# A change to a kernel

A Trainium2 kernel in raw Bass. Each change is traced through the code before it is run; then its result is given, and at the end why.

## The inputs

From the reference program:

~~~python
D_MODEL = 2048
BATCH = 1
SEQ = 256
DEPTH = 1
DEC_BATCH = 8
DEC_SEQ = 1
PAST_LEN = 2048
PAGE_SIZE = 128
N_QK_HEADS = 16
N_V_HEADS = 32
HEAD_K = 128
HEAD_V = 128
KEY_DIM = N_QK_HEADS * HEAD_K
VAL_DIM = N_V_HEADS * HEAD_V
QKV_DIM = 2 * KEY_DIM + VAL_DIM
QKV_CONV = 4
CHUNK = 64
SC_DIM = D_MODEL
SC_CONV = 3
D_FF = ((8 * D_MODEL // 3 + 255) // 256) * 256
PLE_DIM = 256
EPS = 1e-6
IN_SIZES = (KEY_DIM, KEY_DIM, VAL_DIM, VAL_DIM, N_V_HEADS, N_V_HEADS,
            SC_DIM, SC_DIM, SC_DIM, D_MODEL, D_MODEL)
IN_DIM = sum(IN_SIZES)
IN_SPLITS = tuple(int(s) for s in np.cumsum(IN_SIZES)[:-1])
kernel_name = "hybrid_gdn_shortconv_decode_step"
_drawn_inputs = setup_inputs
def setup_inputs(seed: int = 0) -> dict:
    key = jax.random.key(seed)
    ks = jax.random.split(key, 32)
    f32 = jnp.float32
    def nrm(k, shape, scale):
        return jax.random.normal(k, shape, f32) * scale
    def gain(k, shape):
        return 1.0 + 0.02 * jax.random.normal(k, shape, f32)
    return {
        "x_prompt": nrm(ks[0], (BATCH, SEQ, D_MODEL), 1.0),
        "x_sample": nrm(ks[1], (DEC_BATCH, DEC_SEQ, D_MODEL), 1.0),
        "state_gdn": nrm(ks[2], (DEPTH, DEC_BATCH, N_V_HEADS, HEAD_K, HEAD_V), 0.05),
        "state_qkv_conv": nrm(ks[3], (DEPTH, DEC_BATCH, QKV_CONV - 1, QKV_DIM), 1.0),
        "state_short_conv": nrm(ks[4], (DEPTH, DEC_BATCH, SC_CONV - 1, SC_DIM), 1.0),
        "p_prompt": nrm(ks[5], (DEPTH, BATCH, SEQ, PLE_DIM), 1.0),
        "p_sample": nrm(ks[6], (DEPTH, DEC_BATCH, DEC_SEQ, PLE_DIM), 1.0),
        "attn_norm": gain(ks[7], (DEPTH, D_MODEL)),
        "w_in": nrm(ks[8], (DEPTH, D_MODEL, IN_DIM), D_MODEL ** -0.5),
        "qkv_conv_w": nrm(ks[9], (DEPTH, QKV_CONV, QKV_DIM), QKV_CONV ** -0.5),
        "a_log": jnp.log(jax.random.uniform(ks[10], (DEPTH, N_V_HEADS), f32, 1.0, 16.0)),
        "dt_bias": nrm(ks[11], (DEPTH, N_V_HEADS), 0.1),
        "gdn_norm": gain(ks[12], (DEPTH, HEAD_V)),
        "w_gdn_out": nrm(ks[13], (DEPTH, VAL_DIM, D_MODEL), VAL_DIM ** -0.5),
        "sconv_w": nrm(ks[14], (DEPTH, SC_CONV, SC_DIM), SC_CONV ** -0.5),
        "w_sconv_out": nrm(ks[15], (DEPTH, SC_DIM, D_MODEL), SC_DIM ** -0.5),
        "w_o": nrm(ks[16], (DEPTH, D_MODEL, D_MODEL), D_MODEL ** -0.5),
        "ffn_norm": gain(ks[17], (DEPTH, D_MODEL)),
        "w_ffn_gate": nrm(ks[18], (DEPTH, D_MODEL, D_FF), D_MODEL ** -0.5),
        "w_ffn_up": nrm(ks[19], (DEPTH, D_MODEL, D_FF), D_MODEL ** -0.5),
        "w_ffn_down": nrm(ks[20], (DEPTH, D_FF, D_MODEL), D_FF ** -0.5),
        "ple_norm": gain(ks[21], (DEPTH, D_MODEL)),
        "w_ple_gate": nrm(ks[22], (DEPTH, D_MODEL, D_MODEL), D_MODEL ** -0.5),
        "w_ple_proj": nrm(ks[23], (DEPTH, PLE_DIM, D_MODEL), PLE_DIM ** -0.5),
        "final_norm": gain(ks[24], (D_MODEL,)),
    }
def setup_inputs(seed=0):
    import zlib
    import numpy as np
    out = dict(_drawn_inputs(seed))
    spreads = {}
    factors = {'gdn_norm': 8.0, 'ffn_norm': 4.616, 'ple_norm': 8.0, 'final_norm': 2.832}
    for name, (base, spread) in spreads.items():
        noise = np.random.default_rng([zlib.crc32(name.encode()), seed]).standard_normal(out[name].shape)
        drawn = base * np.exp(spread * noise) if base else spread * noise
        out[name] = __import__('jax').numpy.asarray(drawn.astype(out[name].dtype))
    for name, factor in factors.items():
        out[name] = (out[name] * factor).astype(out[name].dtype)
    return out
~~~

## The kernel

This version passes the check below. Parts that the changes do not touch are left out, as marked.

~~~python
from contextlib import ExitStack
import concourse.bass as bass
from concourse import mybir
F32 = mybir.dt.float32
F32R = mybir.dt.float32r
I8 = mybir.dt.int8
ALU = mybir.AluOpType
ACT = mybir.ActivationFunctionType
ds = bass.ds
P = 128
COLS = 256
KT = 4
# ... lines 13 to 22 left out
        self.sem, self.k = sem, 0
# ... lines 24 to 30 left out
    def __init__(self, rows, col, kts, rhs, tiles=2, kind="", arg=0, kt0=0, xready=None):
        self.rows, self.col, self.kts, self.rhs, self.tiles = rows, col, kts, rhs, tiles
        self.kind, self.arg, self.kt0, self.xready = kind, arg, kt0, xready
class Phase:
    def __init__(self, name, iters, pairs):
        self.name, self.iters, self.pairs = name, iters, pairs
        self.pieces = sum(len(q.kts) for q in pairs)
        assert iters == 1 or (self.pieces % RAW == 0 and len(pairs) % 2 == 0), name
def trunk(nc, I, O):
    D = I["w_in"].shape[1]
    T = I["x_prompt"].shape[1]
    NB = I["x_sample"].shape[0]
    N = T + NB
    DTL = D // P
# ... lines 45 to 52 left out
    PD = I["w_ple_proj"].shape[1]
# ... lines 54 to 58 left out
    NPB = DTL // 2
    QSCALE = float(P) ** -0.5
    BLK = T // P
# ... lines 62 to 83 left out
    ident = new("ident", [P, P])
# ... lines 85 to 110 left out
    S = new("S", [P, 4, P])
# ... lines 112 to 156 left out
    pp = at("pp", [P, DTL, N], F32, regT + 4 * DTL * N)
# ... lines 158 to 164 left out
    ssum = at("ssum", [P, BLK + 1, NPB], F32, regS + 17408 + 2112)
    rs = at("rs", [P, BLK + 1], F32, regS + 17408 + 2112 + 128)
    junk = at("junk", [P, BLK + 1, 2 * COLS], F32, regS + 17408 + 2112 + 256)
    assert regS + 17408 + 2112 + 256 + 8 * COLS * (BLK + 1) <= end
    gain = at("gain", [P, D], F32, regO)
    prow = at("prow", [P, BLK + 1, PD], F32, regS)
    phi = at("phi", [P, PD // P, N], F32R, regS + 4096)
    plo = at("plo", [P, PD // P, N], F32R, regS + 8192)
    yrow = at("yrow", [P, BLK + 1, D], F32, regO + 4 * DTL * N)
# ... lines 174 to 179 left out
    with ctx:
        bank = [ctx.enter_context(nc.psum_tensor(f"bank{i}", [P, 512], F32)) for i in range(8)]
        def sem(name):
            return ctx.enter_context(nc.semaphore(name))
        raw_loaded = [sem(f"raw_loaded{i}") for i in range(RAW)]
        hi_ready, lo_ready, piece_used = sem("hi_ready"), sem("lo_ready"), sem("piece_used")
        pair_free = [sem("pair_free0"), sem("pair_free1")]
        xhi_ready, xlo_ready = sem("xhi_ready"), sem("xlo_ready")
        sq_ready, sum_ready, mean_ready, rstd_ready = sem("sq_ready"), sem("sum_ready"), sem("mean_ready"), sem("rstd_ready")
# ... lines 189 to 220 left out
        fg_scaled, a_hi, a_ready = sem("fg_scaled"), sem("a_hi"), sem("a_ready")
        p_in, p_turned, pg_scaled, pg_done = sem("p_in"), sem("p_turned"), sem("pg_scaled"), sem("pg_done")
        acc_sq, acc_done, gain_in, ssum_set = sem("acc_sq"), sem("acc_done"), sem("gain_in"), sem("ssum_set")
# ... lines 224 to 230 stand in the diff
        wo = I["w_o"].rearrange("o (k p) n -> p (o k) n", p=P)
        wfg = I["w_ffn_gate"].rearrange("o (k p) n -> p (o k) n", p=P)
        wfu = I["w_ffn_up"].rearrange("o (k p) n -> p (o k) n", p=P)
        wfd = I["w_ffn_down"].rearrange("o (k p) n -> p (o k) n", p=P)
        wpg = I["w_ple_gate"].rearrange("o (k p) n -> p (o k) n", p=P)
        wpp = I["w_ple_proj"].rearrange("o (k p) n -> p (o k) n", p=P)
        X = (xhi, xlo)
        KTS = DTL // KT
        K4 = [KT] * KTS
        XR = {n: i * DTL for i, n in enumerate(("attn", "yb", "o0", "o1", "mix", "ffn"))}
        XR["ple_p"] = 6 * DTL
        XR["ple"] = 6 * DTL + PD // P
        def mk(rows, col, rhs, kind, arg=0, kts=K4, tiles=2, kt0=0, xr=None):
            return Pair(rows, col, kts, rhs, tiles, kind, arg, kt0, xr)
        def qkvpair(kind, gx):
            if kind[0] == "v":
                p = int(kind[1])
                return mk(win, lambda it, f=gx: 2 * KEY + f(it) * 512 + p * COLS, X, "qkv", ("v", p, gx), xr="attn")
            b = {"q": 0, "k": KEY}[kind]
            return mk(win, lambda it, f=gx: (f(it) + b // COLS) * COLS, X, "qkv", (kind, 0, gx), xr="attn")
        def zpair(p, gx):
            return mk(win, lambda it: Z0 + gx(it) * 512 + p * COLS, X, "z", (p, gx), xr="attn")
# ... lines 253 to 255 left out
        const = lambda n: (lambda it: n)
        def layer_pairs(gx):
            return [qkvpair(k, gx) for k in ("k", "q", "v0", "v1")] + [zpair(0, gx), spair("sc", SC0, gx), spair("sh", SH0, gx), zpair(1, gx)]
        phases = [
            Phase("first", 1, [mk(win, lambda it: A0, X, "ab", tiles=1, xr="attn")] + layer_pairs(const(0))),
            *[Phase(f"group{n}", 1, layer_pairs(const(n))) for n in range(1, NG)],
            Phase("last_group", 1, [spair("sb", SB0, const(i)) for i in range(6)]),
            Phase("sb", 1, [spair("sb", SB0, const(i)) for i in range(6, NPB)]),
            Phase("gates", NPB, [spair("gate", GA0, cur), spair("gate", GB0, cur)]),
            Phase("yb0", 1, [mk(wsc, lambda it, n=n: n * COLS, X, "yb", const(n), xr="yb") for n in range(4)]),
            Phase("yb1", 2, [mk(wsc, lambda it, n=n: (2 * it + 4 + n) * COLS, X, "yb", (lambda it, n=n: 2 * it + 4 + n), xr="yb") for n in range(2)]),
            Phase("ya0", 4, [mk(wga, lambda it, n=n: (2 * it + n) * COLS, X, "ya", (lambda it, n=n: 2 * it + n), xr="o0") for n in range(2)]),
            Phase("ya1", 4, [mk(wga, lambda it, n=n: (2 * it + n) * COLS, X, "ya", (lambda it, n=n: 2 * it + n), kt0=DTL, xr="o1") for n in range(2)]),
            Phase("wo", 1, [mk(wo, lambda it, n=n: n * COLS, X, "addh", const(n), xr="mix") for n in range(NPB)]),
# ... lines 270 to 273 left out
        assert sum(down) == HALF
        for half in range(2):
            for part, lo_, n_ in (("r", 0, FP - NB), ("s", FP - NB, NB)):
# ... lines 277 to 279 left out
                phases.append(Phase(name, n_ // 2 if part == "s" else 1, sum([[
                    mk(wfg, lambda it, gx=gx, r=r: (gx(it) + r) * COLS, X, "fg", (ax, half, r), xr="ffn"),
                    mk(wfu, lambda it, gx=gx, r=r: (gx(it) + r) * COLS, X, "fu", (ax, half, r), xr="ffn")]
# ... lines 283 to 290 stand in the diff
            pc += ph.pieces * ph.iters
            qc += len(ph.pairs) * ph.iters
        PIECES = pc
        by = {ph.name: ph for ph in phases}
        def mul(it, n, c):
            return it * n + c
        def walk(eng, work):
            for ph in phases:
# ... lines 299 to 305 left out
        def steps(table, ph, it, j):
            b = j - KTS if ph.name == "first" else j
            out = []
            for which, gr in (("prev", prev_of(ph, it)), ("cur", cur_of(ph, it))):
                if gr is not None:
# ... lines 311 to 315 left out
        MAKES = {"gates": "yb0", "yb1": "ya0", "ya0": "ya1", "ya1": "wo", "wo": "ffn0r", "down1": "pgate"}
        XKEY = {"yb0": "yb", "ya0": "o0", "ya1": "o1", "wo": "mix", "ffn0r": "ffn", "pgate": "ple"}
        GAIN = {"ffn0r": 320, "pgate": 336}
        XSRC = {"yb0": lambda kt: yb[:, kt, :], "ya0": lambda kt: o_all[:, kt, :], "ya1": lambda kt: o_all[:, DTL + kt, :],
                "wo": lambda kt: sgB[:, kt, :], "ffn0r": lambda kt: h[:, kt, :], "pgate": lambda kt: h[:, kt, :]}
        def makes(ph, it, j):
            i = j - (ph.pieces - 3)
# ... lines 323 to 328 stand in the diff
        def freed_all(eng, ph):
            n = ph.q0 + ph.iters * len(ph.pairs) - 1
# ... lines 331 to 342 left out
                    "prev": {0: ("r",), 2: ("e1",), 4: ("u1",), 6: ("s2", "olo"), 9: ("o",)},
                    "first": {6: ("exponents",), 7: ("lt",)}}
# ... lines 345 to 352 stand in the diff
            sp.dma_start(arow[:, :], I["attn_norm"][0].rearrange("(t p) -> t p", p=P)).then_inc(x_in[0], 16)
            for q in range(4):
# ... lines 355 to 358 left out
            def body(ph, it):
                j = 0
                for q in ph.pairs:
                    kt = q.kt0
                    for n in q.kts:
                        p = ph.p0 + j
                        if p >= RAW:
                            sp.wait_ge(lo_ready, mul(it, ph.pieces, p - RAW + 1))
                        sp.dma_start(raw[:, p % RAW, 0:n, :], q.rows[:, kt:kt + n, ds(q.col(it), COLS)]).then_inc(raw_loaded[p % RAW], 16)
                        kt += n
                        j += 1
            for ph in phases:
# ... lines 371 to 373 left out
            for q in range(4):
                c = slice(512 * q, 512 * q + 512)
                for b in (1, 0):
                    sp.wait_ge(y_out[b], q + 1)
                    sp.dma_start(yo[0, b * P:(b + 1) * P, c], yrow[:, b, c]).then_inc(out_stored, 16)
                if q == 1:
                    sp.wait_ge(y_out[BLK], 1)
                    sp.dma_start(O["y_sample"][:, 0, :], yrow[0:NB, BLK, :]).then_inc(out_stored, 16)
# ... lines 382 to 391 left out
        def _(pool):
# ... lines 393 to 429 left out
            def finish(grp):
                pool.wait_ge(sct_staged, grp + 1)
                pool.sem_inc(pool_passed, 1)
                pool.dma_start(O["sc_p"][0, 0, :, ds(grp * COLS, COLS)], stg2[0:2, :, :].rearrange("p a b -> p (a b)")[:, 0:COLS]).then_inc(sct_stored, 16)
                pool.dma_start(O["sc_s"][0, :, 1, ds(grp * COLS, COLS)], stg2[2:10, :, :].rearrange("p a b -> p (a b)")[:, 0:COLS]).then_inc(sct_stored, 16)
# ... lines 435 to 498 left out
            pool.wait_ge(piece_used, 8)
# ... lines 500 to 541 left out
            def squares_in(n):
                for i in range(1, NPB):
                    if n == 0 and i in (3, 5):
                        load(0, 0, (i - 3) // 2)
                    pool.wait_ge(acc_sq, NPB * n + i + 1)
                    pool.wait_ge(acc_done, (NPB - 1) * n + i - 1) if n or i > 1 else None
                    pool.tensor_tensor(acc[:, :, :], acc[:, :, :], et[:, 2 * (i % 2):2 * (i % 2) + 2, :], ALU.add).then_inc(acc_done, 1)
            squares_in(0)
            for c in range(2):
# ... lines 551 to 556 left out
                if c == 0:
                    for s in range(2):
                        pool.wait_ge(piece_used, by["down0"].p0 + 20 + 16 * s)
# ... lines 560 to 563 left out
            pool.memset(ssum[:, :, :], 1.0).then_inc(ssum_set, 1)
            squares_in(1)
            pool.dma_start(gain[:, :], I["final_norm"].partition_broadcast(P)).then_inc(gain_in, 16)
        @block.tensor
        def _(pe):
# ... lines 569 to 576 left out
            def acc_sums(n):
                pe.wait_ge(acc_done, (NPB - 1) * n)
                mm(bank[4][:, 0:N], ones[:, :], acc[:, 0, :], True, False)
                mm(bank[4][:, 0:N], ones[:, :], acc[:, 1, :], False, True).then_inc(sum_ready, 1)
            def turn_out(i):
                freed(pe, by["pgate"], 0, i)
                if i > 0:
                    pe.wait_ge(y_gained, i)
                for b in range(BLK + 1):
# ... lines 586 to 592 stand in the diff
                if t == 0:
# ... lines 594 to 600 stand in the diff
                B = bank
                heads = [slice(i * CH, i * CH + CH) for i in range(4)]
                def apply(out, vec_, c):
# ... lines 604 to 606 left out
                if slot == "kk":
# ... lines 608 to 612 left out
                    for n in range(4):
                        t = slice((n // 2) * CH, (n // 2 + 1) * CH)
                        pe.transpose(B[6][:, n * P:(n + 1) * P], sqk[:, 2 + n % 2, t], ident[:, :])
# ... lines 616 to 717 left out
            def extra(ph, it, j):
# ... lines 719 to 733 left out
                if ph.name == "first" and j == 9:
# ... lines 735 to 738 left out
                    for q in (Gc, prep[0:32, 3, :], prep[0:32, 5, :], prep[0:32, 6, :]):
                        for c in range(NCH):
                            src = q[:, c * CH:(c + 1) * CH]
                            pe.transpose(bank[7][:, n * 32:(n + 1) * 32], src, ident[0:32, 0:32])
# ... lines 743 to 760 left out
                elif ph.name == "yb0" and j == 2:
                    pe.wait_ge(d_ready, 1)
                    for i in range(2):
                        m = pe.transpose(bank[5][:, i * P:(i + 1) * P], so[:, 0, :, :].rearrange("p a b -> p (a b)")[:, i * P:(i + 1) * P], ident[:, :])
# ... lines 765 to 774 stand in the diff
            def turn_vec():
                pe.wait_ge(v_in, 16 * 10)
                pe.wait_ge(h_copied, DTL // 2)
                pe.wait_ge(h_copied_odd, DTL // 2)
                for i in range(3):
                    r = 113 if i == 2 else P
                    m = pe.transpose(bank[5][:, i * P:i * P + r], vrow[0:r, i, :], ident[0:r, 0:r])
                m.then_inc(vec_turned, 1)
            def turn_states(batch):
# ... lines 784 to 789 left out
                for n, u in enumerate(range(5 * batch, min(5 * batch + 5, DTL))):
                    m = pe.transpose(b[:, 96 * n:96 * n + 96], st_rows[:, u, :], ident[0:96, 0:96])
                if batch == 3:
                    for u in range(4):
                        m = pe.transpose(b[:, 96 + 64 * u:160 + 64 * u], sc_rows[:, u, :], ident[0:64, 0:64])
                m.then_inc(st_turned, 1)
# ... lines 796 to 806 stand in the diff
                                sl = (ph.p0 + j + i) % SPLIT
                                for k in range(KT):
                                    kt = KT * i + k
                                    out = bank[2 * par + t][:, 0:N]
# ... lines 811 to 814 left out
                                if t == 1:
                                    m.then_inc(piece_used, 1)
                            if t == 0:
                                m.then_inc(half_done, 1)
                                turn_out(NPB - 2)
                        continue
                    kt, last = 0, sum(q.kts) - 1
                    for m_ in q.kts:
                        if q.rhs[0] is ahi:
                            pe.wait_ge(a_ready, FP * int(q.xready[3:]) + (kt + m_ + 1) // 2)
                        else:
                            pe.wait_ge(xlo_ready, XR[q.xready] + kt + m_)
                        pe.wait_ge(lo_ready, piece(ph, it, j))
# ... lines 828 to 834 stand in the diff
                                m = mm(out, w[1], q.rhs[0][:, kt + k, :], False, kt + k == last)
                        m.then_inc(piece_used, 1)
# ... lines 837 to 839 left out
            def work(when, ph, it):
                if when == "body":
                    return body(ph, it)
                if ph.name == "first":
                    pe.wait_ge(ident_ready, 1)
                    for _ in range(12):
                        mm(bank[7][:, 0:P], ident[:, :], ident[:, :])
                    pe.wait_ge(x_in[0], 16 * (BLK + 2))
                    pe.transpose(bank[7][:, 0:DTL], arow[:, :], ident[0:DTL, 0:DTL]).then_inc(vec_turned, 1)
                    for kt in range(DTL):
# ... lines 850 to 855 left out
                        for b in range(BLK):
                            pe.transpose(bank[kt % 8][:, b * P:(b + 1) * P], xrow[:, b, kt * P:(kt + 1) * P], ident[:, :])
                        pe.transpose(bank[kt % 8][:, T:N], xrow[0:NB, BLK, kt * P:(kt + 1) * P], ident[0:NB, 0:NB]).then_inc(x_turned, 1)
# ... lines 859 to 864 left out
        def _(act):
# ... lines 866 to 877 left out
            def split(n, at_, cnt):
                act.wait_ge(raw_loaded[at_ % RAW], n)
                if at_ >= SPLIT:
                    act.wait_ge(piece_used, cnt - SPLIT)
                act.activation(whi[:, at_ % SPLIT, :, :], raw[:, at_ % RAW, :, :], ACT.Copy).then_inc(hi_ready, 1)
            def split_ahead(ph, it, j):
                at_ = ph.p0 + j + AHEAD
                if ph is phases[-1] and at_ >= PIECES:
                    return
                split(it * (ph.pieces // RAW * 16) + 16 * (at_ // RAW + 1), at_, it * ph.pieces + at_ + 1)
            def acc_square(ph, i):
                n = NORM["ffn0r" if ph.name == "wo" else "pgate"] - 1
                freed(act, ph, 0, i)
                if i > 2:
                    act.wait_ge(acc_done, (NPB - 1) * n + i - 2)
                dst = acc[:, :, :] if i == 0 else et[:, 2 * (i % 2):2 * (i % 2) + 2, :]
                act.activation(dst, h[:, 2 * i:2 * i + 2, :], ACT.Square).then_inc(acc_sq, 1)
            def out_squares(i):
                act.wait_ge(y_turned, i + 1)
# ... lines 897 to 905 stand in the diff
                    freed_all(act, by["sb"])
                elif name == "ya0" and i == 0:
                    act.wait_ge(so_done, 1)
                elif name in ("wo", "ffn0r", "pgate"):
                    n = by[made_by].q0 + 2 * i + 1
                    for m in (n - 1, n):
                        act.wait_ge(pair_free[m % 2], m // 2 + 1)
                if made_by == "down1":
                    act.wait_ge(piece_used, by["down1"].p0)
                else:
                    act.wait_ge(piece_used, by[name].p0 - 3 + i)
                for kt in range(KT * i, KT * i + KT):
                    scale = {"scale": vec[:, GAIN[name] + kt:GAIN[name] + kt + 1]} if name in GAIN else {}
                    act.activation(xhi[:, kt, :], XSRC[name](kt), ACT.Copy, **scale).then_inc(xhi_ready, 1)
            def gdn(slot, gr):
                flat = lambda v: v.rearrange("p c t -> p (c t)")
                if slot == "qsq":
                    act.wait_ge(silu_done, 4 * gr + 2)
                    act.activation(sq_hi[:, 0, :].rearrange("p (b t) -> p b t", b=2), sqk[:, 0:2, 0:T], ACT.Square)
                    act.activation(QK[:, 1, :].rearrange("p (b t) -> p b t", b=2), sqk[:, 0:2, 0:T], ACT.Square).then_inc(g["qsq"], 1)
# ... lines 926 to 938 left out
                elif slot == "kcopy":
                    act.wait_ge(g["kk"], gr + 1)
                    for n in range(4):
                        m = act.activation(Tt[:, 0, n * P:(n + 1) * P], bank[6][:, n * P:(n + 1) * P], ACT.Square,
                                           accum_out=ksum[:, n // 2, n % 2:n % 2 + 1])
                    m.then_inc(g["ksq"], 1)
                    act.activation(kTok[:, :, :, :].rearrange("p a b c -> p (a b c)"), bank[6][:, :], ACT.Copy).then_inc(g["kcopied"], 1)
                elif slot == "ncopy":
                    act.wait_ge(g["nturned"], gr + 1)
                    act.activation(Nn[:, 0, :], bank[5][:, :], ACT.Copy)
                    act.activation(Nn[:, 1, :], bank[6][:, :], ACT.Copy).then_inc(g["ncopied"], 1)
# ... lines 950 to 964 left out
                elif slot in ("t0c", "f0c"):
                    act.wait_ge(g[{"t0c": "t0", "f0c": "pe0"}[slot]], gr + 1)
                    act.activation(cs[:, 0, :], bank[6][:, :], ACT.Copy).then_inc(g[slot], 1)
                elif slot in ("t1c", "f1c"):
                    act.wait_ge(g[{"t1c": "t1", "f1c": "pe1"}[slot]], gr + 1)
                    act.activation(cs[:, 1, :], bank[5][:, :], ACT.Copy).then_inc(g[slot], 1)
                elif slot == "s1c":
                    act.wait_ge(g["s1"], gr + 1)
                    act.wait_ge(rows_left, gr + 1)
                    act.activation(S[:, :, :].rearrange("p a b -> p (a b)"), bank[5][:, :], ACT.Copy).then_inc(g["s1c"], 1)
# ... lines 975 to 979 left out
                elif slot == "osq":
                    act.wait_ge(g["o1"], gr + 1)
                    act.activation(vTok[:, 1, :, :].rearrange("p b c -> p (b c)"), bank[7][:, :], ACT.Copy)
                    act.activation(sq_hi[:, 1, :], bank[7][:, :], ACT.Square)
                    act.activation(PT[:, 1, :], bank[7][:, :], ACT.Square).then_inc(g["osq"], 1)
# ... lines 985 to 991 left out
                elif slot == "sct":
                    act.wait_ge(sct_turned, gr + 2)
                    act.wait_ge(rows_left, gr + 1)
                    act.activation(stg2[0:10, :, :].rearrange("p a b -> p (a b)")[:, 0:COLS], bank[6][0:10, 0:2 * P], ACT.Copy).then_inc(sct_staged, 1)
            def decay_rows():
# ... lines 997 to 1000 left out
                for c in range(NCH):
                    m = act.activation(prep[R, 6, c * CH:(c + 1) * CH], Gc[:, c * CH:(c + 1) * CH], ACT.Exp,
# ... lines 1003 to 1009 stand in the diff
                if q.kind == "ab":
                    freed(act, ph, it, qi)
# ... lines 1012 to 1021 left out
                elif q.kind == "z":
                    p, gx = q.arg
# ... lines 1024 to 1026 left out
                    for t in range(2):
                        m = act.activation(o_all[:, ds(gx(it) * 4 + 2 * p + t, 1), :].rearrange("p a b -> p (a b)"), bk[t][:, 0:N], ACT.Silu)
                    free(m)
                elif q.kind == "qkv":
                    kind, p, gx = q.arg
# ... lines 1032 to 1041 left out
                elif q.kind == "sh":
                    act.wait_ge(sconv_done, q.arg(it) + 1)
                    for t in range(2):
                        row = yb[:, ds(q.arg(it) * 2 + t, 1), :].rearrange("p a b -> p (a b)")
                        act.activation(row[:, 0:T], cacc[:, t, 0:T], ACT.Copy)
                        m = act.activation(row[:, T:N], cacc[:, t, T + 3::4], ACT.Copy)
                    m.then_inc(yb_ready, 1)
                elif q.kind == "gate":
                    dst = (sgA, sgB)[qi]
                    act.wait_ge(gate_scaled, it * 2 + qi + 1)
                    for t in range(2):
                        m = act.activation(dst[:, ds(it * 2 + t, 1), :].rearrange("p a b -> p (a b)"), bk[t][:, 0:N], ACT.Sigmoid)
                    free(m)
                elif q.kind == "fg":
                    ax, half, r = q.arg
                    act.wait_ge(fg_scaled, ax(it) + (half * FP + r + 1))
                    for t in range(2):
                        m = act.activation(et[:, t, :], bk[t][:, 0:N], ACT.Silu)
                    free(m)
                elif q.kind == "fu":
                    ax, half, r = q.arg
                    freed(act, ph, it, qi)
                    for t in range(2):
# ... lines 1065 to 1078 stand in the diff
                elif q.kind == "pg":
                    act.wait_ge(pg_scaled, q.arg(it) + 1)
                    for t in range(2):
                        m = act.activation(et[:, t, :], bk[t][:, 0:N], ACT.Sigmoid)
                    m.then_inc(pg_done, 1)
            def extra(ph, it, j):
# ... lines 1085 to 1089 left out
                if ph.name == "down1" and it * ph.pieces + j == 25:
                    act.wait_ge(p_turned, 1)
                    for k in range(PD // P):
                        act.activation(phi[:, k, :], bank[5 + k][:, 0:N], ACT.Copy).then_inc(xhi_ready, 1)
                if ph.name == "first" and j == 6:
                    decay_rows()
                for b in ((j - 5,) if j in (5, 6) else (2, 3) if j == 7 else ()) if ph.name == "first" else ():
                    nu = min(5, DTL - 5 * b)
                    act.wait_ge(st_turned, b + 1)
                    m = act.activation(cst[:, :, :].rearrange("p (q u) r -> p q u r", q=4)[:, :, 5 * b:5 * b + nu, :],
                                       bank[5 + b % 3][:, 0:96 * nu].rearrange("p (u q r) -> p q u r", u=nu, q=4), ACT.Copy)
                    if b == 3:
# ... lines 1102 to 1119 stand in the diff
                    act.wait_ge(g["o"], NG + 1)
                    act.activation(sq2[:, 0, :, :], smp[:, 0:2 * HK, :], ACT.Square).then_inc(smp_sq, 1)
                elif ph.name == "sb" and j == 2:
                    act.wait_ge(smp_rec, 1)
                    act.activation(sq2[:, 1, :, :], sq2[:, 1, :, :], ACT.Sqrt).then_inc(smp_root, 1)
                elif ph.name == "yb0" and j == 2:
                    act.wait_ge(d_turned, 1)
                    act.activation(dTs[:, :, :].rearrange("p a b -> p (a b)"), bank[5][:, 0:2 * P], ACT.Copy).then_inc(d_rows, 1)
                    act.activation(so[:, 3, :, :], so[:, 2, :, :], ACT.Square).then_inc(smp_sq, 1)
# ... lines 1129 to 1131 left out
                elif ph.name in ("ffn0s", "ffn1s") and j % 8 in (2, 3, 4, 5):
# ... lines 1133 to 1135 left out
                    for i in range(4 * quarter, 4 * quarter + 4):
                        m = act.activation(sS[:, s, i, :], sS[:, s, i, :], ACT.Copy,
                                           scale=bc[:, ds(it * 2 + (s + 1), 1), 16 * c + i:16 * c + i + 1].rearrange("p a b -> p (a b)"))
                    m.then_inc(n_scaled, 1)
            def soon(ph, qi):
                q = ph.pairs[qi]
                return ph.name != "first" and q.kind == "qkv" and q.arg[0] == "k"
            def work(when, ph, it):
# ... lines 1144 to 1162 left out
                if name == "first":
                    act.wait_ge(vec_ready, 1)
                    for kt in range(DTL):
                        if kt % 2 == 1:
                            act.wait_ge(x_turned, kt + 1)
                            act.activation(hpro[:, kt, :], bank[kt % 8][:, 0:N], ACT.Copy).then_inc(h_copied_odd, 1)
# ... lines 1169 to 1171 left out
                        act.activation(xhi[:, kt, :], hpro[:, kt, :], ACT.Copy, scale=vec[:, 304 + kt:305 + kt]).then_inc(xhi_ready, 1)
# ... lines 1173 to 1180 left out
                elif name == "ffn1r":
                    act.wait_ge(piece_used, ph.p0)
# ... lines 1183 to 1185 left out
            act.wait_ge(mean_ready, 4)
            act.activation(rs[:, :], rs[:, :], ACT.Sqrt).then_inc(rstd_ready, 1)
            act.wait_ge(rstd_ready, 4)
            act.wait_ge(y_gained, NPB)
            for q in range(4):
                c = slice(512 * q, 512 * q + 512)
                act.activation(yrow[:, 0, c], yrow[:, 0, c], ACT.Copy, scale=rs[:, 0:1]).then_inc(y_out[0], 1)
        @block.vector
        def _(dve):
# ... lines 1195 to 1206 left out
            def norm_split(xr, gain, psum=False):
# ... lines 1208 to 1214 left out
                for kt in range(DTL):
                    if psum and kt + 1 < DTL:
                        copy(kt + 1)
                    dve.wait_ge(xhi_ready, xr + kt + 1)
# ... lines 1219 to 1224 left out
            def plain_split(xr, src, n=DTL, dst=(xhi, xlo)):
                for kt in range(n):
                    dve.wait_ge(xhi_ready, xr + kt + 1)
# ... lines 1228 to 1237 left out
            def norm_mean(n):
                dve.wait_ge(sum_ready, n + 1)
                mine.inc(dve.tensor_scalar(rstd[:, :], bank[4][:, 0:N], 1.0 / D, EPS, ALU.mult, ALU.add))
                mine.settle(dve)
                dve.reciprocal(rstd[:, :], rstd[:, :]).then_inc(mean_ready, 1)
                dve.wait_ge(rstd_ready, n + 1)
# ... lines 1244 to 1253 stand in the diff
                return v
            def gdn(slot, gr):
                hd = lambda i: gr * 4 + i
# ... lines 1257 to 1390 left out
            def state_diagonals():
                R = slice(0, 32)
                dve.wait_ge(rows_ready, 1)
                I32 = ident[R, 0:32]
                dve.tensor_scalar(dgs[:, 0, :], I32, prep[R, 5, T - 1:T], None, ALU.mult)
                for b in range(NB):
                    dve.tensor_scalar(dgs[:, 1 + b, :], I32, prep[R, 8, b:b + 1], None, ALU.mult)
# ... lines 1398 to 1408 stand in the diff
                        dve.wait_ge(pg_done, NPB + t)
                        mine.inc(dve.tensor_tensor(et[:, t, :], et[:, t, :], pp[:, DTL - 2 + t, :], ALU.mult))
                        mine.settle(dve)
                        free(dve.tensor_tensor(h[:, DTL - 2 + t, :], h[:, DTL - 2 + t, :], et[:, t, :], ALU.add))
                    return
                dve.wait_ge(piece_used, piece(ph, it, j - 1)) if q.kind != "pp" else None
                B = [b[:, 0:N] for b in bk]
                if q.kind == "ab":
                    R = slice(0, 32)
                    free(dve.tensor_tensor(prep[0:64, 0, :], bk[0][0:64, 0:N], rstd[0:64, :], ALU.mult))
# ... lines 1419 to 1425 left out
                elif q.kind == "qkv":
                    kind, p, gx = q.arg
# ... lines 1428 to 1446 left out
                    dve.wait_ge(pair_free[par], it * (len(ph.pairs) // 2) + (n // 2 + 1))
                    conv(0, 4, lambda j_, t: first_tile + (64 * j_ + t), conv_done)
                elif q.kind == "sc":
                    dve.wait_ge(rows_left, q.arg(it) + 1)
# ... lines 1451 to 1453 left out
                    dve.wait_ge(pair_free[par], it * (len(ph.pairs) // 2) + (n // 2 + 1))
# ... lines 1455 to 1458 left out
                elif q.kind == "sh":
# ... lines 1460 to 1469 left out
                    dve.wait_ge(pair_free[par], it * (len(ph.pairs) // 2) + (n // 2 + 1))
# ... lines 1471 to 1481 left out
                elif q.kind in ("gate", "fg", "pg"):
                    for t in range(2):
                        m = dve.tensor_tensor(B[t], B[t], rstd[:, :], ALU.mult)
                    m.then_inc({"gate": gate_scaled, "fg": fg_scaled, "pg": pg_scaled}[q.kind], 1)
# ... lines 1486 to 1491 left out
                    elif q.kind == "pg":
                        dve.wait_ge(pg_done, q.arg(it) + 1)
# ... lines 1494 to 1536 left out
            def extra(ph, it, j):
# ... lines 1538 to 1551 left out
                elif ph.name == "first" and j == 2:
                    for b in range(BLK + 1):
                        r = P if b < BLK else NB
                        dve.wait_ge(sq_ready, b + 1)
                        m = dve.tensor_scalar(xdiag[0:r, b, 0:r], ident[0:r, 0:r], xsum[0:r, b:b + 1], None, ALU.mult)
# ... lines 1557 to 1561 left out
                if ph.name == "first" and j == 9:
# ... lines 1563 to 1569 left out
                    dve.tensor_copy(bc[:, 0:16, :].rearrange("p a b -> p (a b)"), bank[5][:, :])
                    mine.inc(dve.tensor_copy(bc[:, 16, :], bank[6][:, 0:32]))
                    mine.settle(dve)
# ... lines 1573 to 1582 stand in the diff
                    mine.inc(dve.tensor_scalar(f, bank[5][:, 0:256], EPS, None, ALU.add))
                    mine.settle(dve)
                    dve.reciprocal(f, f).then_inc(smp_rec, 1)
# ... lines 1586 to 1653 left out
            dve.reciprocal(rs[:, :], rs[:, :]).then_inc(mean_ready, 1)
            dve.wait_ge(rstd_ready, 4)
            dve.wait_ge(y_gained, NPB)
            for q in range(4):
                c = slice(512 * q, 512 * q + 512)
                dve.tensor_scalar(yrow[:, 1, c], yrow[:, 1, c], rs[:, 1:2], None, ALU.mult).then_inc(y_out[1], 1)
                if q == 1:
                    dve.tensor_scalar(yrow[0:NB, BLK, :], yrow[0:NB, BLK, :], rs[0:NB, BLK:BLK + 1], None, ALU.mult).then_inc(y_out[BLK], 1)
# ... lines 1662 to 1664 left out
def kernel(**inputs):
# ... lines 1666 to 1669 left out
    arrays, I = {}, {}
    for name in _INS:
        a = np.ascontiguousarray(inputs[name])
        arrays[f"in_{name}"] = a
        I[name] = nc.dram_tensor(f"in_{name}", a.shape, mybir.dt.from_np(a.dtype), kind="ExternalInput").ap()
    one, T, D = inputs["x_prompt"].shape
    depth, NB, HV, DK, DV = inputs["state_gdn"].shape
# ... lines 1677 to 1684 left out
~~~

## The check

Each version is built for the chip and then run in the instruction-level simulator with its race detector on. The run must end, and the outputs must be finite and agree with the reference within bounds. A version can fail by a data race, a semaphore race, a deadlock, NaN or inf, wrong values, a read of memory that it has not written, or a refusal by the build. The simulator fills memory that was never written with NaN and refuses most reads of bytes that still belong to an earlier tile. The race detector takes semaphore waits and drains, with what follows from them, as order. Queue order serves between TensorE's matmuls and transposes, except in the row-tile case below; on another engine it does not order a compute instruction's write after an earlier compute instruction's read, whatever the distance. It also counts as data races, when nothing orders them, two engines on one PSUM bank and 32-partition quadrant, reads included; two matmuls from different row tiles of one tiling mode into one bank and quadrant; and two Pool instructions in which different Q7 cores both read or both write the same 16 partitions, the cores being counted from each operand's start partition. A wait on an engine's compute instruction covers its earlier compute instructions. Most reads of SBUF or PSUM bytes last written under another tensor's name are refused, padding included.

## Change 1, to the kernel above

~~~diff
--- before.py
+++ after.py
@@ -224,7 +224,7 @@
         y_turned, y_squared, y_gained = (sem(n) for n in ("y_turned", "y_squared", "y_gained"))
         y_out = [sem("y_out0"), sem("y_out1"), sem("y_out2")]
         out_stored, states_shifted = sem("out_stored"), sem("states_shifted")
-        half_done = sem("half_done")
+        half_done, pp_free = sem("half_done"), sem("pp_free")
         win = I["w_in"].rearrange("o (k p) n -> p (o k) n", p=P)
         wga = I["w_gdn_out"].rearrange("o (k p) n -> p (o k) n", p=P)
         wsc = I["w_sconv_out"].rearrange("o (k p) n -> p (o k) n", p=P)
@@ -283,8 +283,9 @@
                     for r in range(2 if part == "s" else n_)], [])))
             phases.append(Phase(f"down{half}", 1, [mk(wfd, lambda it, n=n: n * COLS, A, "addh", const(n),
                                                       kts=down, kt0=half * HALF, xr=f"act{half}") for n in range(NPB)]))
-        phases.append(Phase("pproj", 1, [mk(wpp, lambda it, n=n: n * COLS, (phi, plo), "pp", const(n), kts=[PD // P], xr="ple_p") for n in range(NPB)]))
-        phases.append(Phase("pgate", 1, [mk(wpg, lambda it, n=n: n * COLS, X, "pg", const(n), xr="ple") for n in range(NPB)]))
+        phases.append(Phase("pgate", 1, sum([[
+            mk(wpp, lambda it, n=n: n * COLS, (phi, plo), "pp", const(n), kts=[PD // P], xr="ple_p"),
+            mk(wpg, lambda it, n=n: n * COLS, X, "pg", const(n), xr="ple")] for n in range(NPB)], [])))
         pc = qc = 0
         for ph in phases:
             ph.p0, ph.q0 = pc, qc
@@ -323,6 +324,10 @@
             return (MAKES[ph.name], i) if ph.name in MAKES and it == ph.iters - 1 and i >= 0 else (None, 0)
         def piece(ph, it, j):
             return it * ph.pieces + (ph.p0 + j + 1)
+        def pair_of(ph, qi):
+            return ph.q0 + (qi // 2 if ph.name == "pgate" else qi)
+        def proj_end(qi):
+            return KTS * (qi // 2) + qi // 2 + 1
         def freed(eng, ph, it, i):
             n = ph.q0 + i
             eng.wait_ge(pair_free[n % 2], it * (len(ph.pairs) // 2) + (n // 2 + 1))
@@ -345,8 +350,10 @@
         NORM = {"first": 0, "ffn0r": 1, "pgate": 2}
         SUMMED = ("wo", "down1")
         def turned_at(ph, j, lag):
-            i = (j - lag) // 4
-            return i if ph.name == "pgate" and j >= lag and (j - lag) % 4 == 0 and i < NPB - 1 else None
+            i = (j - lag) // (KTS + 1)
+            return i if ph.name == "pgate" and j >= lag and (j - lag) % (KTS + 1) == 0 and i < NPB - 1 else None
+        def turn_bank(b):
+            return bank[5 + b][:, 0:COLS] if b < BLK else bank[5][0:NB, COLS:2 * COLS]
         block = ctx.enter_context(nc.Block())
         @block.sync
         def _(sp):
@@ -586,7 +593,7 @@
                     r = P if b < BLK else NB
                     for t in range(2):
                         c = P * t
-                        m = pe.transpose(bank[5 + b][0:r, c:c + P], h[:, 2 * i + t, b * P:b * P + r], ident[:, :])
+                        m = pe.transpose(turn_bank(b)[0:r, c:c + P], h[:, 2 * i + t, b * P:b * P + r], ident[:, :])
                 m.then_inc(y_turned, 1)
             def turn_half(t):
                 pe.wait_ge(pair_free[(by["pgate"].q0 + NPB - 1) % 2], (by["pgate"].q0 + NPB - 1) // 2 + 1 + t)
@@ -594,7 +601,7 @@
                     pe.wait_ge(y_gained, NPB - 1)
                 for b in range(BLK + 1):
                     r = P if b < BLK else NB
-                    m = pe.transpose(bank[5 + b][0:r, P * t:P * t + P], h[:, DTL - 2 + t, b * P:b * P + r], ident[:, :])
+                    m = pe.transpose(turn_bank(b)[0:r, P * t:P * t + P], h[:, DTL - 2 + t, b * P:b * P + r], ident[:, :])
                 if t == 1:
                     m.then_inc(y_turned, 1)
             def gdn(slot, gr):
@@ -765,10 +772,12 @@
                     m.then_inc(d_turned, 1)
                 elif ph.name == "first" and j == 3:
                     row_sums()
-                elif ph.name in ("ffn0r", "pgate") and j == 2:
+                elif (ph.name, j) in (("ffn0r", 2), ("pgate", 3)):
+                    if ph.name == "pgate":
+                        pe.wait_ge(pp_free, 1)
                     acc_sums(NORM[ph.name])
-                elif turned_at(ph, j, 6) is not None:
-                    turn_out(turned_at(ph, j, 6))
+                elif turned_at(ph, j, 8) is not None:
+                    turn_out(turned_at(ph, j, 8))
                 elif ph.name == "yb0" and j == 4:
                     pe.wait_ge(smp_sq, 2)
                     mm(bank[7][:, 0:256], ones[:, :], so[:, 3, :, :].rearrange("p a b -> p (a b)")).then_inc(smp_sum, 1)
@@ -796,11 +805,18 @@
             def body(ph, it):
                 j = 0
                 for qi, q in enumerate(ph.pairs):
-                    n = ph.q0 + qi
+                    n = pair_of(ph, qi)
                     par = n % 2
-                    if n >= 2:
+                    banks = bank[2 * par], bank[2 * par + 1]
+                    if q.kind == "pp":
+                        banks = bank[4], bank[7]
+                        if qi == 2:
+                            pe.wait_ge(mean_ready, NORM["pgate"] + 1)
+                        if qi > 0:
+                            pe.wait_ge(pp_free, qi // 2)
+                    elif n >= 2:
                         pe.wait_ge(pair_free[par], it * (len(ph.pairs) // 2) + n // 2)
-                    if ph.name == "pgate" and qi == NPB - 1:
+                    if q.kind == "pg" and qi == 2 * NPB - 1:
                         for t in range(2):
                             for i in range(KTS):
                                 pe.wait_ge(lo_ready, piece(ph, it, j + i))
@@ -828,7 +844,7 @@
                         sl = (ph.p0 + j) % SPLIT
                         for t in range(q.tiles):
                             for k in range(m_):
-                                out = bank[2 * par + t][:, 0:N]
+                                out = banks[t][:, 0:N]
                                 w = (whi[:, sl, k, t * P:(t + 1) * P], wlo[:, sl, k, t * P:(t + 1) * P])
                                 mm(out, w[0], q.rhs[0][:, kt + k, :], kt + k == 0, False)
                                 mm(out, w[0], q.rhs[1][:, kt + k, :], False, False)
@@ -897,9 +913,9 @@
                 if i == 0:
                     act.wait_ge(ssum_set, 1)
                 c = slice(COLS * (i % 2), COLS * (i % 2) + COLS)
-                for b in range(BLK + 1):
+                for b in (0, BLK, 1):
                     r = P if b < BLK else NB
-                    act.activation(junk[0:r, b, c], bank[5 + b][0:r, 0:COLS], ACT.Square, accum_out=ssum[0:r, b, i:i + 1]).then_inc(y_squared, 1)
+                    act.activation(junk[0:r, b, c], turn_bank(b)[0:r, :], ACT.Square, accum_out=ssum[0:r, b, i:i + 1]).then_inc(y_squared, 1)
             def hi_group(name, i):
                 made_by = {v: k for k, v in MAKES.items()}[name]
                 if name == "yb0" and i == 0:
@@ -1003,7 +1019,7 @@
                                        scale=-1.0, bias=Gc[:, (c + 1) * CH - 1:(c + 1) * CH])
                 m.then_inc(rows_ready, 1)
             def evac(q, ph, it, qi):
-                n = ph.q0 + qi
+                n = pair_of(ph, qi)
                 par = n % 2
                 bk = bank[2 * par], bank[2 * par + 1]
                 free = lambda m: m.then_inc(pair_free[par], 1)
@@ -1065,14 +1081,14 @@
                         m = act.activation(ahi[:, ds((ax(it) + r) * 2 + t, 1), :], et[:, 2 + t, :].unsqueeze(1), ACT.Copy)
                     m.then_inc(a_hi, 1)
                 elif q.kind == "pp":
-                    act.wait_ge(piece_used, piece(ph, it, qi))
-                    for t in range(2):
-                        m = act.activation(pp[:, 2 * q.arg(it) + t, :], bk[t][:, 0:N], ACT.Copy)
-                    free(m)
+                    act.wait_ge(piece_used, ph.p0 + proj_end(qi))
+                    for t in range(2):
+                        m = act.activation(pp[:, 2 * q.arg(it) + t, :], bank[4 + 3 * t][:, 0:N], ACT.Copy)
+                    m.then_inc(pp_free, 1)
                 elif q.kind == "addh":
                     if ph.name in SUMMED and qi < NPB - 1:
                         acc_square(ph, qi)
-                elif q.kind == "pg" and qi == NPB - 1:
+                elif q.kind == "pg" and qi == 2 * NPB - 1:
                     for t in range(2):
                         act.wait_ge(pg_scaled, NPB + t)
                         act.activation(et[:, t, :], bk[t][:, 0:N], ACT.Sigmoid).then_inc(pg_done, 1)
@@ -1102,18 +1118,18 @@
                         m = act.activation(csc[:, :, :].rearrange("p (q u) r -> p q u r", q=4),
                                            bank[5][:, 96:352].rearrange("p (u q r) -> p q u r", u=4, q=4), ACT.Copy)
                     m.then_inc(st_ready, 1)
-                if turned_at(ph, j, 7) is not None:
-                    out_squares(turned_at(ph, j, 7))
-                elif ph.name in ("ffn0r", "pproj") and j == 0:
+                if turned_at(ph, j, 9) is not None:
+                    out_squares(turned_at(ph, j, 9))
+                elif ph.name in ("ffn0r", "pgate") and j == 0:
                     acc_square(by["wo" if ph.name == "ffn0r" else "down1"], NPB - 1)
-                elif ph.name in NORM and j < 4:
+                elif ph.name in NORM and j < 4 or ph.name == "pgate" and j == 4:
                     if ph.name == "first":
                         if j < BLK + 1:
                             r = P if j < BLK else NB
                             if j:
                                 act.wait_ge(sq_ready, j)
                             act.activation(sqr[0:r, :], xrow[0:r, j, :], ACT.Square, accum_out=xsum[0:r, j:j + 1]).then_inc(sq_ready, 1)
-                    if j == 3:
+                    if j == (4 if ph.name == "pgate" else 3):
                         act.wait_ge(mean_ready, NORM[ph.name] + 1)
                         act.activation(rstd[:, :], rstd[:, :], ACT.Sqrt).then_inc(rstd_ready, 1)
                 elif ph.name == "sb" and j == 0:
@@ -1244,10 +1260,10 @@
             def out_gains(i):
                 if i == 0:
                     dve.wait_ge(gain_in, 16)
-                for b in range(BLK + 1):
+                for b, squares in ((0, 2), (BLK, 2), (1, 3)):
                     r = P if b < BLK else NB
-                    dve.wait_ge(y_squared, (BLK + 1) * i + b + 1)
-                    m = dve.tensor_tensor(yrow[0:r, b, COLS * i:COLS * i + COLS], bank[5 + b][0:r, 0:COLS], gain[0:r, COLS * i:COLS * i + COLS], ALU.mult)
+                    dve.wait_ge(y_squared, (BLK + 1) * i + squares)
+                    m = dve.tensor_tensor(yrow[0:r, b, COLS * i:COLS * i + COLS], turn_bank(b)[0:r, :], gain[0:r, COLS * i:COLS * i + COLS], ALU.mult)
                 m.then_inc(y_gained, 1)
             def col(t, *i):
                 v = t[(slice(None), *i[:-1], ds(i[-1], 1))]
@@ -1398,11 +1414,11 @@
                     m = dve.tensor_scalar(dgs[:, 1 + NB + b, :], I32, prep[R, 3, T + b:T + b + 1], None, ALU.mult)
                 m.then_inc(diag_ready, 1)
             def evac(q, ph, it, qi, j):
-                n = ph.q0 + qi
+                n = pair_of(ph, qi)
                 par = n % 2
                 bk = bank[2 * par], bank[2 * par + 1]
                 free = lambda m: m.then_inc(pair_free[par], 1)
-                if q.kind == "pg" and qi == NPB - 1:
+                if q.kind == "pg" and qi == 2 * NPB - 1:
                     for t in range(2):
                         dve.wait_ge(*((half_done, 1), (piece_used, piece(ph, it, j - 1)))[t])
                         dve.tensor_tensor(bk[t][:, 0:N], bk[t][:, 0:N], rstd[:, :], ALU.mult).then_inc(pg_scaled, 1)
@@ -1573,10 +1589,10 @@
                     mine.inc(dve.tensor_tensor(tok[:, 4, :, :], tok[:, 4, :, :], tok[:, 1, :, :], ALU.mult))
                     mine.settle(dve)
                     dve.sem_inc(tok_ready, 1)
-                elif ph.name in NORM and j == 3:
+                elif ph.name in NORM and j == (4 if ph.name == "pgate" else 3):
                     norm_mean(NORM[ph.name])
-                elif turned_at(ph, j, 7) is not None:
-                    out_gains(turned_at(ph, j, 7))
+                elif turned_at(ph, j, 9) is not None:
+                    out_gains(turned_at(ph, j, 9))
                 elif ph.name == "sb" and j == 1:
                     dve.wait_ge(smp_sum, 1)
                     f = sq2[:, 1, :, :].rearrange("p a b -> p (a b)")
~~~

### Trace

**Step 1. Hunks.**
- New semaphore `pp_free`.
- `pproj` is merged into `pgate`: 16 pairs alternating pp and pg, 8·(1+4) = 40 pieces.
- New `pair_of` (`q0 + qi//2` in pgate) and `proj_end`.
- `turned_at` gets period 5. New `turn_bank`: banks 5 and 6, with the sample block in `bank[5][0:8, 256:512]`.
- PE `turn_out` and `turn_half` use `turn_bank`.
- PE `acc_sums` for pgate moves to j=3 behind `pp_free`; the turn lag becomes 8.
- PE body: pp pairs write banks 4 and 7 and wait on `pp_free` and `mean_ready`, not on `pair_free`.
- ACT `out_squares` runs in order (0, BLK, 1). The pp evacuation increments `pp_free`. Lag 9; the rstd Sqrt moves to j=4.
- DVE `out_gains` waits 2, 2, 3; `evac` uses `pair_of`; `norm_mean` moves to j=4; lag 9.

**Step 2. Numbers.** DTL=16, NPB=8, KTS=4, N=264, BLK=2. pp pair n (qi=2n) is piece j=5n; pg pair n is pieces 5n+1 to 5n+4. Let Q = `pgate.q0` = `down1.q0`+8.

**Step 3. `proj_end`.** With qi=2n it gives 5n+1, so the wait is `piece_used >= p0+5n+1`: qi=0 gives p0+1, qi=2 gives p0+6, qi=14 gives p0+36. Each equals the count after piece 5n. `pp` rows 2n+t come from `bank[4+3t]`, matching `banks = bank[4], bank[7]`.

**Step 4. `pair_free` counts.** pp no longer increments them, so pg pair n is pair number Q+n. PE waits `pair_free[par] >= (Q+n)//2`, which is the release of pair Q+n-2; for n=0 that is down1 pair 6. `freed(pe, by["pgate"], 0, i)` uses `q0+i` and `turn_half` uses `q0+NPB-1`; both agree with `pair_of`. `qc` adds 16 for pgate, but pgate is the last phase. `freed_all` is called with `by["sb"]` in the printed lines.

**Step 5. Does pp pair n>0 overwrite banks 4 and 7 early?** `pe.wait_ge(pp_free, qi // 2)` covers ACT's copies of pair n-1. The increment rides on the t=1 copy, and a wait on an engine's compute instruction covers its earlier compute instructions. Closed.

**Step 6. Bank 4 shared with `acc_sums`.** At j=3 PE waits `pp_free >= 1`, then `acc_done >= 14`, and writes bank 4 with start True. DVE `norm_mean(2)` waits `sum_ready >= 3`, reads bank 4, settles, and the reciprocal raises `mean_ready` to 3. pp pair 1 waits `mean_ready >= 3`, which follows that read. ACT's next read of bank 4 follows `piece_used >= p0+6`. pp pair 0 writes bank 4 after ffn0r's `norm_mean(1)`; later DVE `lo_ready` increments waited by PE cover that read. The final `mean_ready` value 4 is unchanged.

**Step 7. pp pair 0 against earlier users of banks 5 to 7.** `phi` is copied from `bank[5 + k]`, k=0,1, at down1 j=25. PE waits `xlo_ready >= XR["ple_p"]+2`, which `plain_split` raises after `xhi_ready`, so the copies are behind it. Bank 7 was previously rewritten by `turn_out(0)` later in time; now its first write comes about 14 pieces earlier. The printed readers of bank 7 lie in the gdn slots and yb0, long before. Users of bank 7 during the FFN phases, if any, are in left-out lines.

**Step 8. Can PE and ACT wait in a cycle at j=3?** The call points of `extra` and `evac` in the ACT and DVE bodies are left out. The printed lines give the needs. PE at j=3 needs ACT's pp(0) evacuation and `acc_square(down1, 7)`, the latter at ACT j=0. That square waits on down1's last pair being freed and on `acc_done >= 12`, neither of which depends on pgate matmuls. The pp(0) evacuation needs `piece_used >= p0+1`, raised by PE at piece 0. ACT's Sqrt at j=4 waits `mean_ready >= 3`, and DVE `norm_mean` sits at j=4 too; both are one step after PE's j=3, the same spacing as 2 and 3 before. A cycle forms only if ACT places evac(qi=0) after its j=4 extra, or after a split that needs a later `piece_used`. The pair ends at j=0 and the printed lines do not show such a placement.

**Step 9. The last `hi_group`.** `makes` gives i = 0..2 inside down1; group 3 is made elsewhere, in left-out lines, probably at the phase start. It waits down1 pairs 6 and 7 (`n = q0+7`). pg pair 0 needs kt 12..15 at piece 4. Nothing in that wait depends on pgate's PE work. With `phi` made at down1 j=25, the XR ordering of these increments is untouched by the diff. Any left-out line naming `by["pproj"]` would raise at build; none is printed.

**Step 10. Does pg(n)'s DVE read of `pp` follow ACT's write?** DVE waits `pg_done >= n+1`, raised by ACT's sigmoid in evac(2n+1), which follows evac(2n) on ACT and so covers its copies. For the last pair, `pg_done >= NPB + t` covers rows 14 and 15 alike. `rstd` scaling of pg(0) comes after piece 4, behind `norm_mean` at j=4 if `extra` precedes the pair's evac, as the shift from j=3 (last piece of the old pg(0)) to j=4 (last piece of the new) preserves.

**Step 11. `turned_at`.** PE: j = 8, 13, ..., 33 give i = 0..5. j=38 lies in the last pair, whose special branch calls `turn_out(NPB - 2)` itself, as j=30 did before. ACT and DVE: j = 9, 14, ..., 39 give i = 0..6. pg(i) ends at 5i+4, the PE turn sits at 5i+8: offset 4, against 3 before, the extra piece being pp. ACT's `turned_at` j values never collide with j=0 or j=4.

**Step 12. Bank 5 now holds two blocks: do ACT and DVE meet?** The Trainium skill, "PSUM — Partial Sum Buffer", says two engines on one bank and quadrant collide even on disjoint columns, reads included. ACT's order gives counts 3i+1 (b=0, bank 5), 3i+2 (sample, bank 5), 3i+3 (bank 6). DVE reads bank 5 at 3i+2 twice and bank 6 at 3i+3, so ACT has left bank 5 first. PE's next turn waits `y_gained >= i`, attached to the last DVE read. ACT's next squares wait `y_turned`. `turn_half(0)` waits `y_gained >= NPB-1`.

**Step 13. Written bits and legality.** Six transposes write disjoint columns: 0:128, 128:256, 256:384, 384:512 of bank 5, and 0:256 of bank 6. None accumulates. `turn_bank(BLK)[0:r, c:c+P]` is [8,128], inside the bank. `junk[0:r, b, c]` and `ssum` indices are per b, unchanged. pp groups start with `kt + k == 0`, one group per bank.

**Step 14. Weight slots.** Pieces still total 40 for the merged phase with `iters` 1, so the RAW assertion is skipped. A pp piece loads 2 of 4 rows; the other rows were written under `raw` by earlier pieces.

**Step 15. Weighing.** No printed line shows a fault. The riskiest new access is PE's reuse of bank 4 between the pp matmuls and `acc_sums`, closed by `pe.wait_ge(pp_free, 1)` and `pe.wait_ge(mean_ready, NORM["pgate"] + 1)`. Residual risk lies in the unseen placement of evac calls and unseen bank 7 readers. The forecast is a pass.

Verdict before the run: it passes the check (chance of passing: 66 in 100).

### Result

The version passed the check. It also gave the right result on a Trainium2 chip.

## Why change 1 passed

A near version failed with a data race:

~~~text
PsumBankConflict: PSUM bank conflict (core 0): DVE READ(bank5) and the earlier Activation READ(bank5) both use PSUM bank 5, partitions 0-31, and nothing orders them: the earlier instruction is Activation instruction #1831 and engine DVE is only synchronized with Activation instructions through #1829.
Prior Instruction I-29610 : ACT Activation out=[dt.float32@junk_126_set+1024:[[1536, 8], [1, 256]], dt.float32@ssum_124_set+16:[[24, 8], [1, 1]]] in=[dt.float32@bank5_set+256:[[512, 8], [1, 256]], 0, 1, 0] func=ActivationFunctionType.Square  update:S[y_squared]++1
[cut]
~~~

From that version to this one:

~~~diff
--- before.py
+++ after.py
@@ -914,5 +914,5 @@
                     act.wait_ge(ssum_set, 1)
                 c = slice(COLS * (i % 2), COLS * (i % 2) + COLS)
-                for b in range(BLK + 1):
+                for b in (0, BLK, 1):
                     r = P if b < BLK else NB
                     act.activation(junk[0:r, b, c], turn_bank(b)[0:r, :], ACT.Square, accum_out=ssum[0:r, b, i:i + 1]).then_inc(y_squared, 1)
@@ -1261,7 +1261,7 @@
                 if i == 0:
                     dve.wait_ge(gain_in, 16)
-                for b in range(BLK + 1):
+                for b, squares in ((0, 2), (BLK, 2), (1, 3)):
                     r = P if b < BLK else NB
-                    dve.wait_ge(y_squared, (BLK + 1) * i + b + 1)
+                    dve.wait_ge(y_squared, (BLK + 1) * i + squares)
                     m = dve.tensor_tensor(yrow[0:r, b, COLS * i:COLS * i + COLS], turn_bank(b)[0:r, :], gain[0:r, COLS * i:COLS * i + COLS], ALU.mult)
                 m.then_inc(y_gained, 1)
~~~

The tight spot is `turn_bank`, which puts the sample block in `bank[5][0:NB, COLS:2 * COLS]`, beside block 0. The deciding rule is printed in the check. The Trainium skill, "PSUM — Partial Sum Buffer", agrees: two engines on one bank and quadrant collide, even read against read on disjoint columns.

The near version kept `range(BLK + 1)`. ACT read banks 5, 6, 5, raising `y_squared` to 3i+1, 3i+2, 3i+3. DVE read bank 5 after only 3i+1, so ACT's sample read was unordered with it. The message fits: I-29610 reads `bank5_set+256` on 8 partitions, and `ssum_124_set+16` gives b=2, i=0. It is #1831, two past #1829, likely block 0's square. The DVE instruction is cut off; it is likely the b=0 read in `out_gains`. Before the change the same loops were safe because `bank[5 + b]` gave the sample block bank 7.

This version runs `for b in (0, BLK, 1)`, so both bank 5 squares are done at 3i+2. The waits `((0, 2), (BLK, 2), (1, 3))` hold both DVE reads of bank 5 until then, and bank 6 until 3i+3. `y_gained` and `y_turned` order the next turn.

Bank 4's reuse is held by `pp_free` and `mean_ready`; a version without those waits is not run. The near version on a chip is not run.

The trace in hindsight. Step 12 decided it, with the right counts (3i+2, 3i+2, 3i+3). Step 15 ranked bank 4 as riskiest, while the near version's race was on bank 5.

Step 7 is false in "The printed readers of bank 7 lie in the gdn slots and yb0". The yb0 line `mm(bank[7][:, 0:256], ...)` writes it. Apart from the change's own pp copies from `bank[4 + 3 * t]`, the printed readers are the `osq` slot and, in `first`, `bank[kt % 8]` and `bank[5 + b % 3]`. All of them are early, so the conclusion stands.

Steps 6 (`lo_ready` on DVE), 7, 8, 9 and 10 rested on left-out lines; step 9's "probably" was a guess. The pass settles those doubts: no cycle at j=3, no flagged late bank 7 reader, no build failure over `pproj`.

To carry over. When a change packs two blocks into one PSUM bank that both ACT and DVE read, check that DVE's first read of that bank waits for the count of ACT's last read of it in the same quadrant. A per-block wait is no longer enough.
